# A change to a kernel

A Trainium2 kernel in Tile for eight cores. Each change is traced through the code before it is run; then its result is given, and at the end why.

## The inputs

From the reference program:

~~~python
D_MODEL = 1024
BATCH = 1
SEQ = 512
DEPTH = 2
N_MEM = 256
HEAD_DIM = 64
ROPE_DIM = HEAD_DIM // 4
ROPE_THETA = 500000.0
RMS_EPS = 1e-6
N_TOK_HEADS = 12
N_MEM_HEADS = 4
MIX_WIDTH = (N_TOK_HEADS + N_MEM_HEADS) * HEAD_DIM
MEM_Q = N_MEM_HEADS * HEAD_DIM
D_FF = ((8 * D_MODEL // 3 + 255) // 256) * 256
Q_BLOCK = 128
DSA_KV_RANK = 128
DSA_NOPE = HEAD_DIM - ROPE_DIM
IDX_HEADS = 8
IDX_DIM = 64
DSA_TOPK_MAX = 256
DSA_COLS = [N_TOK_HEADS * HEAD_DIM, DSA_KV_RANK, ROPE_DIM,
            IDX_HEADS * IDX_DIM, IDX_DIM, IDX_HEADS, MEM_Q]
NSA_GROUPS = 2
NSA_HPG = N_TOK_HEADS // NSA_GROUPS
CMP_LEN = 32
CMP_STRIDE = 16
CMP_HIDDEN = 128
SLC_LEN = 64
SLC_TOP_MAX = 16
WIN = 512
NSA_Q_BLOCK = 64
FORCE_SCORE = 1e9
NSA_KV = NSA_GROUPS * HEAD_DIM
NSA_COLS = [N_TOK_HEADS * HEAD_DIM, NSA_KV, NSA_KV, NSA_KV, NSA_KV, NSA_KV, NSA_KV,
            N_TOK_HEADS * 3, MEM_Q]
N_A = (DEPTH + 1) // 2
N_B = DEPTH // 2
kernel_name = "hybrid_dsa_nsa_memory_trunk"
def setup_float32(seed: int = 0) -> dict:
    key = jax.random.key(0)
    ks = jax.random.split(key, 24)
    def w(k, shape, fan_in):
        return jax.random.normal(k, shape, jnp.float32) * fan_in ** -0.5
    def gain(k, shape):
        return 1.0 + 0.02 * jax.random.normal(k, shape, jnp.float32)
    return {
        "x": jax.random.normal(ks[0], (BATCH, SEQ, D_MODEL), jnp.float32),
        "mem": jax.random.normal(ks[1], (BATCH, N_MEM, D_MODEL), jnp.float32),
        "attn_norm": gain(ks[2], (DEPTH, D_MODEL)),
        "mem_norm": gain(ks[3], (DEPTH, D_MODEL)),
        "ffn_norm": gain(ks[4], (DEPTH, D_MODEL)),
        "final_norm": gain(ks[5], (D_MODEL,)),
        "dsa_w_in": w(ks[6], (N_A, D_MODEL, sum(DSA_COLS)), D_MODEL),
        "dsa_ckv_norm": gain(ks[7], (N_A, DSA_KV_RANK)),
        "dsa_w_uk": w(ks[8], (N_A, DSA_KV_RANK, DSA_NOPE), DSA_KV_RANK),
        "dsa_w_uv": w(ks[9], (N_A, DSA_KV_RANK, HEAD_DIM), DSA_KV_RANK),
        "nsa_w_in": w(ks[10], (N_B, D_MODEL, sum(NSA_COLS)), D_MODEL),
        "nsa_cmp_pos_k": 0.1 * jax.random.normal(ks[11], (N_B, CMP_LEN, HEAD_DIM), jnp.float32),
        "nsa_cmp_pos_v": 0.1 * jax.random.normal(ks[12], (N_B, CMP_LEN, HEAD_DIM), jnp.float32),
        "nsa_cmp_k_w1": w(ks[13], (N_B, CMP_LEN * HEAD_DIM, CMP_HIDDEN), CMP_LEN * HEAD_DIM),
        "nsa_cmp_k_w2": w(ks[14], (N_B, CMP_HIDDEN, HEAD_DIM), CMP_HIDDEN),
        "nsa_cmp_v_w1": w(ks[15], (N_B, CMP_LEN * HEAD_DIM, CMP_HIDDEN), CMP_LEN * HEAD_DIM),
        "nsa_cmp_v_w2": w(ks[16], (N_B, CMP_HIDDEN, HEAD_DIM), CMP_HIDDEN),
        "mem_w_kv": w(ks[17], (DEPTH, D_MODEL, 2 * MEM_Q), D_MODEL),
        "w_o": w(ks[18], (DEPTH, MIX_WIDTH, D_MODEL), MIX_WIDTH),
        "ffn_w_in": w(ks[19], (DEPTH, D_MODEL, 2 * D_FF), D_MODEL),
        "ffn_w_down": w(ks[20], (DEPTH, D_FF, D_MODEL), D_FF),
    }
def setup_float32(seed=0):
    import zlib
    import numpy as np
    out = dict(_drawn_inputs(seed))
    spreads = {}
    factors = {'attn_norm': 2.761,
     'mem_norm': 8.0,
     'ffn_norm': 2.759,
     'final_norm': 7.303,
     'dsa_ckv_norm': 8.0,
     'nsa_cmp_pos_k': 8.0,
     'nsa_cmp_pos_v': 8.0}
    for name, (base, spread) in spreads.items():
        noise = np.random.default_rng([zlib.crc32(name.encode()), seed]).standard_normal(out[name].shape)
        drawn = base * np.exp(spread * noise) if base else spread * noise
        out[name] = __import__('jax').numpy.asarray(drawn.astype(out[name].dtype))
    for name, factor in factors.items():
        out[name] = (out[name] * factor).astype(out[name].dtype)
    return out
def setup_inputs():
    return {k: jnp.asarray(v).astype(jnp.bfloat16) for k, v in setup_float32(0).items()}
~~~

## The kernel

This version passes the check below. Parts that the changes do not touch are left out, as marked.

~~~python
import math
import numpy as np
import ml_dtypes
from concourse import mybir
import concourse.bass as bass
from concourse.kernels.custom_comms.mesh import tile_mesh_allgather_device, tile_mesh_alltoall_device
F32 = mybir.dt.float32
BF = mybir.dt.bfloat16
H16 = mybir.dt.float16
ACT = mybir.ActivationFunctionType
ALU = mybir.AluOpType
AX = mybir.AxisListType
GROUPS = [list(range(8))]
NEG = -1e30
EPS = 1e-6
def input_shard_spec():
    c = ("core_a", "core_b", "hbm")
    return {
        "mem_w_kv": (None, None, c),
        "ffn_w_down": (None, c, None),
    }
def _tables():
    inv = 500000.0 ** (-np.arange(0, 16, 2, dtype=np.float64) / 16)
    ang = np.arange(512, dtype=np.float64)[:, None] * inv[None, :]
    cos, sin = np.cos(ang), np.sin(ang)
    u = np.arange(64)
    tab = np.zeros((8, 128, 40), np.float32)
    for r in range(8):
        t = 128 * (u // 16) + 16 * r + (u % 16)
        for half in range(2):
# ... lines 31 to 36 left out
            v[:, 33] = t - 256 * half
    return tab
def kernel(tc, ins, outs):
    nc = tc.nc
    V, S, P, T, Y = nc.vector, nc.scalar, nc.gpsimd, nc.tensor, nc.sync
    pid = nc.partition_id()
    eye = np.eye(128, dtype=np.float32)
    d_tab = nc.inline_tensor(_tables(), name="tab")
    d_idf = nc.inline_tensor(eye, name="idf")
    rows = np.arange(768)
    ed = (rows[None, :] // 12 == np.arange(64)[:, None]).astype(ml_dtypes.bfloat16)
    en = (np.arange(384)[None, :] // 6 == np.arange(64)[:, None]).astype(ml_dtypes.bfloat16)
    d_ed = nc.inline_tensor(ed, name="ed")
    d_en = nc.inline_tensor(np.concatenate([en, en], 0), name="en")
    pos_row = np.concatenate([np.arange(512, dtype=np.float32), np.arange(32, dtype=np.float32) * 16 + 31])
    d_pos = nc.inline_tensor(np.tile(pos_row[None], (128, 1)), name="posr")
    with tc.sbuf_pool(name="sb", bufs=1) as sb, tc.sbuf_pool(name="rot", bufs=2) as rot, tc.sbuf_pool(name="rot3", bufs=3) as rot3, \
            tc.psum_pool(name="ps", bufs=2) as ps, tc.psum_pool(name="ps1", bufs=1) as ps1, \
            tc.tile_pool(name="dr", bufs=1, space=bass.MemoryType.DRAM) as dr:
        def ptile(tag, shape, dt=F32):
            return ps.tile(shape, dt, name=tag, tag=tag)
        def po(shape, dt=F32):
            return ps1.tile(shape, dt, name="o", tag="o")
        def px(shape, dt=F32):
            return ps1.tile(shape, dt, name="x", tag="x")
        def pt(shape, dt=F32):
            return ptile("t", shape, dt)
        def pS():
            return ptile("S", [128, 2, 512], F32)
        def sbt(name, shape, dt=F32, tag=None):
            return sb.tile(shape, dt, name=name, tag=tag or name)
        warm = sbt("warm", [1, 2])
        V.memset(warm[:], 0.0)
        S.activation(out=warm[:], in_=warm[:], func=ACT.Exp)
        xt = sbt("xt", [64, 1024], BF)
        idf = sbt("idf", [128, 128])
        gall = sbt("gall", [56, 128], BF)
        w0 = sbt("w0", [128, 8, 1828], BF, "win")
        win = ins["dsa_w_in"][0].rearrange("(k p) c -> p k c", p=128)
        def load_x(q, i):
            q.dma_start(out=xt[16 * i:16 * i + 16, :], in_=ins["x"][0][bass.ds(pid * 16 + 128 * i, 16), :])
        S.dma_start(out=idf[:], in_=d_idf[:])
        load_x(Y, 0)
        S.dma_start(out=gall[0:16, :], in_=ins["attn_norm"].rearrange("a (k p) -> (a k) p", p=128))
        load_x(Y, 1)
        load_x(S, 2)
        load_x(Y, 3)
        for kk in range(4):
            Y.dma_start(out=w0[:, 2 * kk:2 * kk + 2, 768:1496], in_=win[:, 2 * kk:2 * kk + 2, 768:1496])
        tab2 = sbt("tab2", [128, 40])
        S.dma_start(out=tab2[:], in_=d_tab[bass.ds(pid, 1)].rearrange("o u c -> (o u) c"))
        tab = tab2[0:64]
        memt = sbt("memt", [128, 2, 1024], BF, "part")
        Y.dma_start(out=memt[:], in_=ins["mem"][0].rearrange("(a p) d -> p a d", p=128))
        posr2 = sbt("posr2", [128, 544])
        Y.dma_start(out=posr2[:], in_=d_pos[:])
        wukv = sbt("wukv", [128, 112], BF)
        Y.dma_start(out=wukv[:, 0:48], in_=ins["dsa_w_uk"][0])
        Y.dma_start(out=wukv[:, 48:112], in_=ins["dsa_w_uv"][0])
        gck = sbt("gck", [64, 128], BF)
        Y.dma_start(out=gck[:], in_=ins["dsa_ckv_norm"][:, :].to_broadcast([64, 128]))
        Y.dma_start(out=gall[16:32, :], in_=ins["mem_norm"].rearrange("a (k p) -> (a k) p", p=128))
        Y.dma_start(out=gall[32:48, :], in_=ins["ffn_norm"].rearrange("a (k p) -> (a k) p", p=128))
        Y.dma_start(out=gall[48:56, :], in_=ins["final_norm"].rearrange("(k p) -> k p", p=128))
        wm = sbt("wm", [128, 2, 8, 64], BF)
        for l in range(2):
            Y.dma_start(out=wm[:, l], in_=ins["mem_w_kv"][l].rearrange("(k p) c -> p k c", p=128))
        Y.dma_start(out=w0[:, :, 0:768], in_=win[:, :, 0:768])
        Y.dma_start(out=w0[:, :, 1496:1752], in_=win[:, :, 1496:1752])
        edt = sbt("edt", [64, 768], BF)
        Y.dma_start(out=edt[:], in_=d_ed[:])
        ent = sbt("ent", [128, 384], BF)
        Y.dma_start(out=ent[:], in_=d_en[:])
        idb = sbt("idb", [128, 128], BF)
        V.tensor_copy(out=idb[:], in_=idf[:])
        idh = sbt("idh", [128, 128], H16)
        V.tensor_copy(out=idh[:], in_=idf[:])
        mh = sbt("mh", [128, 2])
        P.memset(mh[:], -0.5)
        onesb = sbt("onesb", [128, 1], BF)
        P.memset(onesb[:], 1.0)
        zb = sbt("zb", [128, 128], BF)
        P.memset(zb[:], 0.0)
        onesf = sbt("onesf", [64, 128])
        P.memset(onesf[:], 1.0)
        istk = sbt("istk", [128, 64], H16)
        V.tensor_tensor(out=istk[:], in0=idf[:, 0:64], in1=idf[:, 64:128], op=ALU.add)
        i2 = sbt("i2", [64, 128], H16)
        for half in range(2):
            P.tensor_copy(out=i2[:, 64 * half:64 * half + 64], in_=idf[0:64, 0:64])
        def rsqrt(out, v, n):
            P.tensor_tensor(out=out, in0=v, in1=mh[0:v.shape[0], 0:n], op=ALU.pow)
        cos16 = tab[:, 0:16]
        sin16 = tab[:, 16:32]
        def rope(eng, out, src, H, nm):
            t1 = sbt(nm + "a", [64, H, 16], F32)
            t2 = sbt(nm + "b", [64, H, 16], F32)
            cb = cos16.unsqueeze(1).to_broadcast([64, H, 16])
            s0 = sin16[:, 0:8].unsqueeze(1).to_broadcast([64, H, 8])
            s1 = sin16[:, 8:16].unsqueeze(1).to_broadcast([64, H, 8])
            eng.tensor_tensor(out=t1[:], in0=src[:, :, 0:16], in1=cb, op=ALU.mult)
            eng.tensor_tensor(out=t2[:, :, 0:8], in0=src[:, :, 8:16], in1=s0, op=ALU.mult)
            eng.tensor_tensor(out=t2[:, :, 8:16], in0=src[:, :, 0:8], in1=s1, op=ALU.mult)
            eng.tensor_tensor(out=out[:, :, 0:16], in0=t1[:], in1=t2[:], op=ALU.add)
        xps = pt([128, 8, 64], BF)
        for k in range(8):
            T.transpose(xps[:, k, :], xt[0:64, 128 * k:128 * k + 128], idb[0:64, 0:64])
        gps = pt([128, 16], BF)
        T.transpose(gps[:], gall[0:16, :], idb[0:16, 0:16])
        gT = sbt("gT", [128, 56])
        V.tensor_copy(out=gT[:, 0:16], in_=gps[:])
        def gbc(idx, n):
            return gT[:, idx * 8:idx * 8 + 8].unsqueeze(2).to_broadcast([128, 8, n])
        xgf = sbt("xgf", [128, 8, 64])
        V.tensor_tensor(out=xgf[:], in0=xps[:], in1=gbc(0, 64), op=ALU.mult)
        xhl = sbt("xhl", [128, 8, 128], BF)
        S.copy(out=xhl[:, :, 0:64], in_=xgf[:])
        V.tensor_tensor(out=xhl[:, :, 64:128], in0=xgf[:], in1=xhl[:, :, 0:64], op=ALU.subtract)
        ss0 = sbt("ss0", [64, 1])
        junk = sbt("junk", [128, 1024], BF)
        S.activation(out=junk[0:64, :], in_=xt[:], func=ACT.Square, accum_out=ss0[:])
        V.tensor_scalar(out=ss0[:], in0=ss0[:], scalar1=1.0 / 1024, scalar2=EPS, op0=ALU.mult, op1=ALU.add)
        rsqrt(ss0[:], ss0[:], 1)
        rs0 = ss0
        rs8 = sbt("rs8", [64, 1])
        V.tensor_scalar(out=rs8[:], in0=rs0[0:64, :], scalar1=0.125, scalar2=None, op0=ALU.mult)
        xT = sbt("xT0", [128, 8, 64], F32, "xr0")
        S.copy(out=xT[:], in_=xps[:])
        x16 = sbt("x16", [128, 8, 64], H16)
        V.tensor_copy(out=x16[:], in_=xgf[:])
        def comb(out, pst, n, nm):
            tmp = sbt(nm, [64, n])
            S.copy(out=tmp[:], in_=pst[64:128, 0:n])
            V.tensor_tensor(out=out, in0=pst[0:64, 0:n], in1=tmp[:], op=ALU.add)
        p1 = po([128, 216])
        for k in range(8):
            T.matmul(p1[:, 144:216], lhsT=xhl[:, k, :], rhs=w0[:, k, 1424:1496], start=k == 0, stop=k == 7)
# ... lines 174 to 176 left out
        comb(c1[:], p1[:], 216, "c1t")
        V.tensor_scalar(out=c1[:], in0=c1[:], scalar1=rs0[:], scalar2=None, op0=ALU.mult)
        rope(V, c1[:, 144:208].unsqueeze(1), c1[:, 144:208].unsqueeze(1), 1, "rki")
        ks = sbt("ks", [64, 2, 2, 64], H16)
        kin_ = c1[:, 144:208].unsqueeze(1).to_broadcast([64, 2, 64])
        S.copy(out=ks[:, 0], in_=kin_)
        V.tensor_tensor(out=ks[:, 1], in0=kin_, in1=ks[:, 0], op=ALU.subtract)
        kps = pt([128, 2, 64], H16)
        for a in range(2):
            T.transpose(kps[:, a, :], ks[:, a].rearrange("p a d -> p (a d)"), idh[0:64, 0:64])
        kiT = sbt("kiT", [128, 128], H16)
        V.tensor_copy(out=kiT[:], in_=kps[:].rearrange("p a t -> p (a t)"))
        kiAll = sbt("kiAll", [128, 8, 128], H16)
        tile_mesh_allgather_device(tc, kiAll[:], kiT[:], "R p f -> S p R f", replica_groups=GROUPS)
        gps2 = pt([128, 56], BF)
        T.transpose(gps2[:], gall[:], idb[0:56, 0:56])
        S.copy(out=gT[:, 16:56], in_=gps2[:, 16:56])
        ssm = sbt("ssm", [128, 2])
        for a in range(2):
            S.activation(out=junk[:], in_=memt[:, a, :], func=ACT.Square, accum_out=ssm[:, a:a + 1])
        rsm = sbt("rsm", [128, 2])
        P.tensor_scalar(out=rsm[:], in0=ssm[:], scalar1=1.0 / 1024, scalar2=EPS, op0=ALU.mult, op1=ALU.add)
        rsqrt(rsm[:], rsm[:], 2)
        Dm = sbt("Dm", [128, 2, 128], H16)
        for a in range(2):
            S.activation(out=Dm[:, a, :], in_=idf[:], func=ACT.Copy, scale=rsm[:, a:a + 1])
        memT = sbt("memT", [128, 8, 256], H16, "hA0")
        for kk in range(2):
            mp = pS()
            mpv = mp[:].rearrange("p s (k n) -> p (s k) n", n=256)
            for k in range(4):
                for a in range(2):
                    T.matmul(mpv[:, k, 128 * a:128 * a + 128], lhsT=memt[:, a, 128 * (4 * kk + k):128 * (4 * kk + k) + 128], rhs=Dm[:, a, :], start=True, stop=True)
            S.copy(out=memT[:, 4 * kk:4 * kk + 4, :], in_=mpv)
        wmg = sbt("wmg", [128, 8, 2, 64], H16)
        for l in range(2):
            P.tensor_tensor(out=wmg[:, :, l], in0=wm[:, l], in1=gbc(2 + l, 64), op=ALU.mult)
        sg = sbt("sg", [64, 8], H16)
        V.tensor_scalar(out=sg[:], in0=c1[:, 208:216], scalar1=0.0, scalar2=2.0, op0=ALU.is_ge, op1=ALU.mult)
        V.tensor_scalar(out=sg[:], in0=sg[:], scalar1=-1.0, scalar2=None, op0=ALU.add)
        wabs = sbt("wabs", [64, 8])
        V.scalar_tensor_tensor(out=wabs[:], in0=c1[:, 208:216], scalar=8 ** -0.5 * 64 ** -0.5, in1=sg[:], op0=ALU.mult, op1=ALU.mult)
        V.tensor_scalar(out=wabs[:], in0=wabs[:], scalar1=rs0[:], scalar2=None, op0=ALU.mult)
        p2 = px([128, 512])
        for k in range(8):
            T.matmul(p2[:], lhsT=xhl[:, k, :], rhs=w0[:, k, 912:1424], start=k == 0, stop=k == 7)
        qi = sbt("qi", [64, 8, 64])
        comb(qi[:].rearrange("p h d -> p (h d)"), p2[:], 512, "qit")
        rope(V, qi[:], qi[:], 8, "rqi")
        V.tensor_tensor(out=qi[:], in0=qi[:], in1=wabs[:].unsqueeze(2).to_broadcast([64, 8, 64]), op=ALU.mult)
        qs = sbt("qs", [64, 8, 2, 64], H16)
        S.copy(out=qs[:, :, 0, :], in_=qi[:])
        V.tensor_tensor(out=qs[:, :, 1, :], in0=qi[:], in1=qs[:, :, 0, :], op=ALU.subtract)
        qps = pt([128, 8, 64], H16)
        for h in range(8):
            T.transpose(qps[:, h, :], qs[:, h].rearrange("p a d -> p (a d)"), idh[0:64, 0:64])
        qiT = sbt("qiT", [128, 512], H16)
        S.copy(out=qiT[:], in_=qps[:].rearrange("p h d -> p (h d)"))
        wps = pt([128, 8])
        T.matmul(wps[:], lhsT=i2[:], rhs=sg[:], start=True, stop=True)
        wsel = sbt("wsel", [128, 4])
        for half in range(2):
            b = 64 * half
            V.tensor_copy(out=wsel[b:b + 64, :], in_=wps[b:b + 64, :].rearrange("p (a b) -> p a b", b=2)[:, :, half])
        Wd = sbt("Wd", [128, 4, 64], H16)
        V.tensor_tensor(out=Wd[:], in0=istk[:].unsqueeze(1).to_broadcast([128, 4, 64]), in1=wsel[:].unsqueeze(2).to_broadcast([128, 4, 64]), op=ALU.mult)
        ss2 = sbt("ss2", [64, 1])
        S.activation(out=junk[0:64, 0:128], in_=c1[:, 0:128], func=ACT.Square, accum_out=ss2[:])
        rs2 = sbt("rs2", [64, 1])
        V.tensor_scalar(out=rs2[:], in0=ss2[:], scalar1=1.0 / 128, scalar2=EPS, op0=ALU.mult, op1=ALU.add)
        rsqrt(rs2[:], rs2[:], 1)
        ckn = sbt("ckn", [64, 128], H16)
        V.scalar_tensor_tensor(out=ckn[:], in0=c1[:, 0:128], scalar=rs2[:], in1=gck[:], op0=ALU.mult, op1=ALU.mult)
        cps = pt([128, 64], H16)
        T.transpose(cps[:], ckn[:], idh[0:64, 0:64])
        ckT = sbt("ckT", [128, 64], H16)
        S.copy(out=ckT[:], in_=cps[:])
        kvp = po([64, 112])
        T.matmul(kvp[:], lhsT=ckT[:], rhs=wukv[:], start=True, stop=True)
        kv16 = sbt("kv16", [64, 128], H16)
        V.tensor_copy(out=kv16[:, 16:128], in_=kvp[:])
        rope(V, kv16[:, 0:64].unsqueeze(1), c1[:, 128:144].unsqueeze(1), 1, "rkr")
        kvt = pt([128, 64], H16)
        T.transpose(kvt[:], kv16[:], idh[0:64, 0:64])
        pay = sbt("pay", [128, 64], H16)
        S.copy(out=pay[:], in_=kvt[:])
        kvAll = sbt("kvAll", [128, 8, 64], H16)
        tile_mesh_allgather_device(tc, kvAll[:], pay[:], "R p f -> S p R f", replica_groups=GROUPS)
        mq = px([128, 256])
        for k in range(8):
            T.matmul(mq[:], lhsT=wmg[:, k].rearrange("p l c -> p (l c)"), rhs=memT[:, k, :], start=k == 0, stop=k == 7)
        kvm = sbt("kvm", [128, 256], H16)
        S.copy(out=kvm[:], in_=mq[:])
        kvmA = sbt("kvmA", [128, 8, 256], H16)
        tile_mesh_allgather_device(tc, kvmA[:], kvm[:], "R p f -> S p R f", replica_groups=GROUPS)
        cb = sbt("cb", [64, 512])
        V.tensor_scalar(out=cb[:], in0=posr2[0:64, 0:512], scalar1=tab[:, 32:33], scalar2=NEG, op0=ALU.is_gt, op1=ALU.mult)
        cb2 = sbt("cb2", [128, 256])
        V.tensor_scalar(out=cb2[:], in0=posr2[:, 0:256], scalar1=tab2[:, 33:34], scalar2=NEG, op0=ALU.is_gt, op1=ALU.mult)
        kin1 = kiAll[:, :, 0:64].rearrange("d r (i p) -> d i r p", i=4)
        kin2 = kiAll[:, :, 64:128].rearrange("d r (i p) -> d i r p", i=4)
        R = []
        lps = [pS(), pS()]
        for hp in range(4):
            lp = lps[hp // 2][:, hp % 2, :]
            T.matmul(lp, lhsT=qiT[:, 128 * hp:128 * hp + 128], rhs=kin1, start=True, stop=False)
            T.matmul(lp, lhsT=qiT[:, 128 * hp:128 * hp + 128], rhs=kin2, start=False, stop=True)
            r = rot3.tile([128, 2, 512], H16, name="R%d" % hp, tag="npT" if hp % 2 else "npp")
            S.activation(out=r[:, 0], in_=lp, func=ACT.Relu)
            V.scalar_tensor_tensor(out=r[:, 1], in0=lp, scalar=0.0, in1=r[:, 0], op0=ALU.max, op1=ALU.subtract)
            R.append(r)
        hps = [po([128, 256]), px([128, 256])]
        for half in range(2):
            b = 64 * half
            for hp in range(4):
                for a in range(2):
                    T.matmul(hps[half][b:b + 64, :], lhsT=Wd[:, hp, :], rhs=R[hp][:, a, 256 * half:256 * half + 256], start=hp + a == 0, stop=hp + a == 4)
        sc2 = sbt("sc2", [128, 256])
        for half in range(2):
            b = 64 * half
            V.tensor_tensor(out=sc2[b:b + 64, :], in0=hps[half][b:b + 64, :], in1=cb2[b:b + 64, :], op=ALU.add)
        sps = pt([64, 512])
        for hp in range(4):
# ... lines 300 to 302 left out
        S.copy(out=sp1[:], in_=sps[:])
        sc = cb
        P.tensor_tensor(out=sc[:], in0=sp1[:], in1=cb[:], op=ALU.add)
# ... lines 306 to 317 left out
        q16 = sbt("q16", [64, 1024], H16, "q16")
        S.activation(out=q16[:, 0:512], in_=p3[0:64, 0, :], func=ACT.Identity, scale=rs8[:])
        S.activation(out=q16[:, 512:1024], in_=p3[0:64, 1, :], func=ACT.Identity, scale=rs8[:])
        qh = q16[:, 0:768].rearrange("p (h d) -> p h d", d=64)
        rope(P, qh, qh, 12, "rq")
# ... lines 323 to 325 left out
        qT = sbt("qT", [64, 64, 12], H16)
        S.copy(out=qT[:], in_=qtp[:].rearrange("d h t -> d t h"))
        qTf = qT[:].rearrange("d t h -> d (t h)")
        def mem_values(l):
            vm = sbt("vm%d" % l, [128, 2, 4, 64], H16)
            vp = pt([128, 2, 4, 64], H16)
            for c in range(2):
                for h in range(4):
                    T.transpose(vp[:, c, h, :], kvmA[64 * l:64 * l + 64, 4 + h, 128 * c:128 * c + 128], idh[64 * l:64 * l + 64, 64 * l:64 * l + 64])
            S.copy(out=vm[:], in_=vp[:])
            return vm
        def stage_a(tile):
            subs, n, nr = tile["subs"], len(tile["subs"]), tile["rows"]
            sp = pS()
            tile["scores"](sp)
            mn = rot3.tile([128, 2, 2], F32, name="amn")
            for m, (off, nk) in enumerate(subs):
                if nk == 128 * tile["same"] and m:
                    continue
                if tile["same"]:
                    V.tensor_reduce(out=mn[0:nr, :, 0:n], in_=sp[0:nr, :, 0:n * nk].rearrange("p s (m k) -> p s m k", m=n), axis=AX.X, op=ALU.max, negate=True)
                else:
                    V.tensor_reduce(out=mn[0:nr, :, m], in_=sp[0:nr, :, off:off + nk], axis=AX.X, op=ALU.max, negate=True)
            pp = rot3.tile([128, 2, 512], H16, name="npp", tag="npp")
            ls = rot3.tile([128, 2, 2], F32, name="als")
            for s in range(2):
                for m, (off, nk) in enumerate(subs):
                    S.activation(out=pp[0:nr, s, off:off + nk], in_=sp[0:nr, s, off:off + nk], func=ACT.Exp, bias=mn[0:nr, s, m:m + 1], accum_out=ls[0:nr, s, m:m + 1])
            rl = rot3.tile([128, 2, 2], F32, name="arl")
            V.reciprocal(out=rl[0:nr, :, 0:n], in_=ls[0:nr, :, 0:n])
            if tile.get("gate") is not None:
                V.tensor_tensor(out=rl[0:nr, :, 0:n], in0=rl[0:nr, :, 0:n], in1=tile["gate"], op=ALU.mult)
            D = rot3.tile([128, 2, 2, 128], H16, name="nD", tag="nD")
            for s in range(2):
                for m in range(n):
                    if s:
                        S.activation(out=D[0:nr, s, m, 0:nr], in_=idh[0:nr, 0:nr], func=ACT.Copy, scale=rl[0:nr, s, m:m + 1])
                    else:
                        V.tensor_scalar(out=D[0:nr, s, m, 0:nr], in0=idh[0:nr, 0:nr], scalar1=rl[0:nr, s, m:m + 1], scalar2=None, op0=ALU.mult)
            tile["pp"], tile["D"] = pp, D
        def stage_b(tile):
            pp, D, nr = tile["pp"], tile["D"], tile["rows"]
            pT = rot3.tile([128, 2, 4, 128], H16, name="npT", tag="npT")
            for s in range(2):
                tp = pt([128, 4, 128])
                nb = 0
                for m, (off, nk) in enumerate(tile["subs"]):
                    for b in range(nk // 128):
                        T.matmul(tp[:, nb, 0:nr], lhsT=pp[0:nr, s, off + 128 * b:off + 128 * b + 128], rhs=D[0:nr, s, m, 0:nr], start=True, stop=True)
                        nb += 1
                (S.copy if s else V.tensor_copy)(out=pT[:, s, 0:nb, 0:nr], in_=tp[:, 0:nb, 0:nr])
            tile["pv"](pT)
            if "done" in tile:
                tile["done"]()
        def pipeline(tiles):
            prev = None
            for tile in tiles:
                if "before" in tile:
                    tile["before"]()
                stage_a(tile)
                if prev is not None:
                    stage_b(prev)
                prev = tile
            stage_b(prev)
        def mem_tile(l, qmv, oT, vm):
# ... lines 391 to 394 left out
            qm = sbt("qm%d" % l, [128, 4, 64], H16)
            S.copy(out=qm[b0:b0 + 64], in_=mt[b0:b0 + 64])
            def scores(sp):
                for h in range(4):
                    c = 64 * (h % 2)
                    T.matmul(sp[c:c + 64, h // 2, 0:256], lhsT=qm[b0:b0 + 64, h, :], rhs=kvmA[b0:b0 + 64, h, :], start=True, stop=True)
            def pv(pT):
                op = pt([128, 2, 128])
                for pr in range(2):
                    for c in range(2):
                        T.matmul(op[:, pr, :], lhsT=vm[:, c, 2 * pr:2 * pr + 2, :].rearrange("p a d -> p (a d)"), rhs=pT[:, pr, c, :], start=c == 0, stop=c == 1)
                for half in range(2):
                    b = 64 * half
                    S.copy(out=oT[b:b + 64, 6:8, :], in_=op[b:b + 64, :, b:b + 64])
            return {"subs": ((0, 256),), "same": 2, "rows": 128, "scores": scores, "pv": pv}
        oT0 = sbt("oT0", [128, 8, 64], H16)
        vm0 = mem_values(0)
        mt0 = mem_tile(0, q16[:, 768:1024], oT0, vm0)
        vm1 = mem_values(1)
        def gate(dst, src):
            P.tensor_copy(out=dst, in_=src)
# ... lines 416 to 418 left out
        def load_wo(l, after):
            w = sbt("wo%d" % l, [128, 8, 1024], BF, "wo")
            gate(w[0:1, 0, 0:1], after)
            Y.dma_start(out=w[:], in_=ins["w_o"][l].rearrange("(k p) c -> p k c", p=128))
            wo.append(w)
# ... lines 424 to 439 left out
        load_ffn(0, kvmA[0:1, 0, 0:1])
        wn = sbt("wn", [128, 8, 1828], BF, "win")
        wv = ins["nsa_w_in"][0].rearrange("(k p) c -> p k c", p=128)
        w1 = sbt("w1", [128, 2, 16, 128], BF)
        w2 = sbt("w2", [128, 2, 64], BF)
        pe = sbt("pe", [32, 2, 64], BF)
        gate(wn[0:1, 0, 768:769], kvmA[0:1, 0, 0:1])
        Y.dma_start(out=wn[:, :, 768:1572], in_=wv[:, :, 768:1572])
        for kv, nm in enumerate(("k", "v")):
            Y.dma_start(out=w2[:, kv, :], in_=ins["nsa_cmp_%s_w2" % nm][0])
            Y.dma_start(out=pe[:, kv, :], in_=ins["nsa_cmp_pos_%s" % nm][0])
        def load_w1(after):
            for kv in range(2):
                gate(w1[0:1, kv, 0, 0:1], after)
            for kv, nm in enumerate(("k", "v")):
                Y.dma_start(out=w1[:, kv], in_=ins["nsa_cmp_%s_w1" % nm][0].rearrange("(q p) h -> p q h", p=128))
        def load_wn(after):
            for c in (0, 1572):
                gate(wn[0:1, 0, c:c + 1], after)
            Y.dma_start(out=wn[:, :, 0:768], in_=wv[:, :, 0:768])
            Y.dma_start(out=wn[:, :, 1572:1828], in_=wv[:, :, 1572:1828])
        HS = (slice(0, 32), slice(32, 64))
        def rstd(sq, n, nm):
            sp = px([64, 1])
            for k in range(8):
                T.matmul(sp[0:n, :], lhsT=sq[:, k, :], rhs=onesb[:], start=k == 0, stop=k == 7)
            rs = sbt(nm + "rs", [64, 1])
            V.tensor_scalar(out=rs[0:n, :], in0=sp[0:n, :], scalar1=1.0 / 1024, scalar2=EPS, op0=ALU.mult, op1=ALU.add)
            rsqrt(rs[0:n, :], rs[0:n, :], 1)
            return rs
        def gained(out, xT, gi):
            V.tensor_tensor(out=out, in0=xT, in1=gbc(gi, 32), op=ALU.mult)
        def warmup(src, rhs, n):
            wp = pt([64, 512])
            m = src.shape[-1]
            for _ in range(n):
                T.matmul(wp[0:m, :], lhsT=src, rhs=rhs, start=True, stop=True)
        def mix(l, h, oT, xin):
            pp = px([128, 8, 32])
            for m in range(8):
                for kk in range(8):
                    T.matmul(pp[:, m, :], lhsT=wo[l][:, kk, 128 * m:128 * m + 128], rhs=oT[:, kk, HS[h]], start=kk == 0, stop=kk == 7)
            nm = "f%d%d" % (l, h)
            xa = sbt(nm + "xa", [128, 8, 32], F32, "xa%d" % h)
            V.tensor_tensor(out=xa[:], in0=xin, in1=pp[:], op=ALU.add)
            sq = sbt(nm + "sq", [128, 8, 32], BF, "nsq%d" % h)
            S.activation(out=sq[:], in_=xa[:], func=ACT.Square)
            xg = sbt(nm + "xg", [128, 8, 32], F32, "nxg%d" % h)
            gained(xg[:], xa[:], 4 + l)
            rs = rstd(sq, 32, nm)
            dg = sbt(nm + "dg", [32, 32], F32, "fdg%d" % h)
            V.tensor_scalar(out=dg[:], in0=idf[0:32, 0:32], scalar1=rs[0:32, :], scalar2=None, op0=ALU.mult)
            bps = px([128, 32])
            T.matmul(bps[:], lhsT=onesf[0:32, :], rhs=dg[:], start=True, stop=True)
            hT = sbt(nm + "h", [128, 8, 32], BF, "fh%d" % h)
            V.tensor_tensor(out=hT[:], in0=xg[:], in1=bps[:].unsqueeze(1).to_broadcast([128, 8, 32]), op=ALU.mult)
            hA = sbt("hA%d%d" % (l, h), [128, 8, 8, 32], BF, "hA%d" % h)
            tile_mesh_allgather_device(tc, hA[:].rearrange("p r k t -> p r (k t)"), hT[:].rearrange("p k t -> p (k t)"), "R p f -> S p R f", replica_groups=GROUPS)
            return xa, hA
        def ffn_send(l, h, hA):
            a = sbt("a%d%d" % (l, h), [128, 3, 256], BF, "ffa%d" % h)
            for c in range(3):
                n = 128 if c < 2 else 96
                gp = pS()
                for gu in range(2):
                    for k in range(8):
                        T.matmul(gp[0:n, gu, 0:256], lhsT=wg[l][:, gu, k, 128 * c:128 * c + n], rhs=hA[:, :, k, :], start=k == 0, stop=k == 7)
                th = rot.tile([128, 256], F32, name="fth")
                S.activation(out=th[0:n, :], in_=gp[0:n, 0, 0:256], func=ACT.Tanh, scale=0.5)
                s1 = rot.tile([128, 256], F32, name="fs1")
                V.scalar_tensor_tensor(out=s1[0:n, :], in0=th[0:n, :], scalar=1.0, in1=gp[0:n, 0, 0:256], op0=ALU.add, op1=ALU.mult)
                V.scalar_tensor_tensor(out=a[0:n, c, :], in0=s1[0:n, :], scalar=0.5, in1=gp[0:n, 1, 0:256], op0=ALU.mult, op1=ALU.mult)
            part = sbt("part%d%d" % (l, h), [128, 8, 8, 32], BF, ("part", "part2")[h])
            for mm in range(4):
                dp = (px if mm % 2 else po)([128, 2, 256])
                for q in range(2):
                    m = 2 * mm + q
                    for c in range(3):
                        n = 128 if c < 2 else 96
                        T.matmul(dp[:, q, :], lhsT=wd[l][0:n, c, 128 * m:128 * m + 128], rhs=a[0:n, c, :], start=c == 0, stop=c == 2)
                src = dp[:].rearrange("p q (s u) -> p s q u", u=32)
                (S.copy if mm % 2 else V.tensor_copy)(out=part[:, :, 2 * mm:2 * mm + 2, :], in_=src)
            rcv = sbt("rcv%d%d" % (l, h), [128, 8, 256], BF, ("rcv", "rcv2")[h])
            tile_mesh_alltoall_device(tc, rcv[:], part[:].rearrange("p s m u -> p s (m u)"), replica_groups=GROUPS)
            return part, rcv
        def ffn_recv(l, h, xa, part, rcv):
            if h and not l:
                warmup(part[:, 0, 0, :], wd[l][:, 0, 0:512], 12)
            yp = pt([128, 8, 32])
            for r in range(8):
                T.matmul(yp[:].rearrange("p k t -> p (k t)"), lhsT=idb[:], rhs=rcv[:, r, :], start=r == 0, stop=r == 7)
            xb = sbt("xb%d%d" % (l, h), [128, 8, 32], F32, "xb%d" % h)
            V.tensor_tensor(out=xb[:], in0=xa[:], in1=yp[:], op=ALU.add)
            return xb
        Vd = sbt("Vd", [128, 4, 2, 64], H16)
        vN = sbt("vN", [128, 4, 8, 16], H16)
        P.tensor_copy(out=vN[64:128], in_=kvAll[64:128].rearrange("d r (i p) -> d i r p", i=4))
        vp = pt([128, 4, 64], H16)
        for i in range(4):
            T.transpose(vp[:, i], vN[64:128, i].rearrange("d r p -> d (r p)"), idh[64:128, 64:128])
        S.copy(out=Vd[:], in_=vp[:].unsqueeze(2).to_broadcast([128, 4, 2, 64]))
        kn = kvAll[0:64].rearrange("d r (i p) -> d i r p", i=4)
        OO = []
        mc0 = sbt("mc0", [64, 128], BF)
        V.tensor_scalar(out=mc0[:], in0=posr2[0:64, 0:128], scalar1=tab[:, 32:33], scalar2=NEG, op0=ALU.is_gt, op1=ALU.mult)
        st = [None, None]
        def dsa_tile(iis):
            subs = []
            off = 0
            for i in iis:
                subs.append((off, 128 * i + 128))
                off += 128 * i + 128
            def scores(sp):
                for s in range(2):
                    for i, (o, nk) in zip(iis, subs):
                        cols = slice(192 * i + 96 * s, 192 * i + 96 * s + 96)
                        T.matmul(sp[0:96, s, o:o + nk], lhsT=qTf[:, cols], rhs=kn[:, 0:i + 1], start=True, stop=False)
                        T.matmul(sp[0:96, s, o:o + nk], lhsT=edt[:, cols], rhs=Mb[:, 0:nk] if i else mc0[:], start=False, stop=True)
            def pv(pT):
                if iis[0] % 2 == 0:
                    OO.append(po([128, 2, 2, 96]))
                for s in range(2):
                    n = 0
                    for i in iis:
                        for b in range(i + 1):
                            T.matmul(OO[i // 2][:, i % 2, s, :], lhsT=Vd[:, b].rearrange("p a d -> p (a d)"), rhs=pT[:, s, n, 0:96], start=b == 0, stop=b == i)
                            n += 1
            return {"subs": tuple(subs), "same": iis[0] + 1 if len(iis) == 1 else 0, "rows": 96, "scores": scores, "pv": pv}
        def dsa_half(h):
            Of = OO[h][:].rearrange("p a s n -> p (a s n)")
            for par in range(2):
                b = 64 * par
                src = Of[b:b + 64, :].rearrange("d (t hp q) -> d hp t q", hp=6, q=2)[:, :, :, par]
                (S.copy if par else V.tensor_copy)(out=oT0[b:b + 64, 0:6, HS[h]], in_=src)
            st[h] = mix(0, h, oT0, xT[:, :, HS[h]])
        pipeline([dsa_tile((0,)), mt0])
        mvp = pt([64, 128])
        T.matmul(mvp[:], lhsT=idf[64:128, 64:128], rhs=m8[64:128, :], start=True, stop=True)
        mg = sbt("mg", [64, 128])
        V.tensor_tensor(out=mg[:], in0=mvp[:], in1=m8[0:64, ::-1], op=ALU.max)
        thr = sbt("thr", [64, 1])
        V.tensor_reduce(out=thr[:], in_=mg[:], axis=AX.X, op=ALU.min)
        V.tensor_scalar(out=thr[:], in0=thr[:], scalar1=-1e29, scalar2=None, op0=ALU.max)
        Mb = sbt("Mb", [64, 512], BF)
        V.tensor_scalar(out=Mb[:], in0=sc[:], scalar1=thr[:], scalar2=NEG, op0=ALU.is_lt, op1=ALU.mult)
# ... lines 585 to 590 left out
        for h in range(2):
            pr.append(ffn_send(0, h, st[h][1]))
            if h:
                load_wo(1, pr[1][1][0:1, 0, 0:1])
                load_ffn(1, pr[1][1][0:1, 0, 0:1])
            else:
                load_wn(pr[0][1][0:1, 0, 0:1])
        xb = [ffn_recv(0, h, st[h][0], *pr[h]) for h in range(2)]
        rc = sbt("rc", [128, 2, 8, 10], H16)
        for kv in range(2):
            for half in range(2):
                pp = pt([128, 32], BF)
                T.transpose(pp[64 * half:64 * half + 64, :], pe[:, kv, :], idb[0:32, 0:32])
                for ab in range(2):
                    S.copy(out=rc[64 * half:64 * half + 64, kv, :, 8 + ab],
                           in_=pp[64 * half:64 * half + 64, :].rearrange("d (ab p h) -> d ab p h", ab=2, h=2)[:, ab, :, half])
        mcb = sbt("mcb", [128, 544], BF)
        V.tensor_scalar(out=mcb[:], in0=posr2[:], scalar1=tab2[:, 32:33], scalar2=NEG, op0=ALU.is_gt, op1=ALU.mult)
        hn = sbt("hn", [128, 8, 64], H16)
        sq1 = sbt("sq1", [128, 8, 64], BF)
        for h in range(2):
            gained(hn[:, :, HS[h]], xb[h][:], 1)
            S.activation(out=sq1[:, :, HS[h]], in_=xb[h][:], func=ACT.Square)
        rs1 = rstd(sq1, 64, "n1")
        rsq = sbt("rsq", [64, 1])
        V.tensor_scalar(out=rsq[:], in0=rs1[:], scalar1=0.125, scalar2=None, op0=ALU.mult)
        rsg = sbt("rsg", [64, 1])
        V.tensor_scalar(out=rsg[:], in0=rs1[:], scalar1=0.5, scalar2=None, op0=ALU.mult)
        def proj(dst, lo, n):
            for k in range(8):
                T.matmul(dst, lhsT=hn[:, k, :], rhs=wn[:, k, lo:lo + n], start=k == 0, stop=k == 7)
# ... lines 622 to 624 left out
        cdup = sbt("cdup", [64, 4, 2, 64], H16)
        S.activation(out=cdup[:], in_=kp[0:64, 0, 0:256].rearrange("p (a d) -> p a d", d=64).unsqueeze(2).to_broadcast([64, 4, 2, 64]), func=ACT.Copy, scale=rs1[:])
        nk16 = sbt("nk16", [64, 512], H16)
        V.tensor_scalar(out=nk16[:, 0:256], in0=kp[0:64, 0, 256:512], scalar1=rs1[:], scalar2=None, op0=ALU.mult)
        S.activation(out=nk16[:, 256:512], in_=kp[0:64, 1, 0:256], func=ACT.Copy, scale=rs1[:])
        gsb = sbt("gsb", [64, 36])
        S.activation(out=gsb[:], in_=kp[0:64, 1, 256:292], func=ACT.Tanh, scale=rsg[:])
        ct = pt([128, 2, 2, 64], H16)
        for kv in range(2):
            for g in range(2):
                T.transpose(ct[:, kv, g, :], cdup[:, 2 * kv + g].rearrange("p a d -> p (a d)"), idh[0:64, 0:64])
        for kv in range(2):
            for half in range(2):
                b = 64 * half
                src = ct[b:b + 64, kv].rearrange("d g (i p h) -> d p (g i) h", i=4, h=2)[:, :, :, half]
                (S.copy if half else V.tensor_copy)(out=rc[b:b + 64, kv, :, 0:8], in_=src)
        ap_ = px([128, 2, 2, 10])
        for kv in range(2):
            for ab in range(2):
                for q in range(8):
                    T.matmul(ap_[:, kv, ab, :], lhsT=w1[:, kv, 8 * ab + q, :], rhs=rc[:, kv, q, :], start=q == 0, stop=q == 7)
        AB = sbt("AB", [128, 2, 2, 10])
        V.tensor_copy(out=AB[:], in_=ap_[:])
        ABA = sbt("ABA", [128, 8, 40], F32, "qit")
        tile_mesh_allgather_device(tc, ABA[:], AB[:].rearrange("p a b c -> p (a b c)"), "R p f -> S p R f", replica_groups=GROUPS)
        bia = sbt("bia", [128, 2])
        V.tensor_tensor(out=bia[:], in0=AB[:, :, 0, 8], in1=AB[:, :, 1, 9], op=ALU.add)
        kv4 = nk16[:].rearrange("p (b x h d) -> p b x h d", b=2, x=2, d=64)[:, :, 0]
        t1 = sbt("rk1", [64, 2, 2, 16])
        t2 = sbt("rk2", [64, 2, 2, 16])
        def b4(ap, n):
            return ap.unsqueeze(1).unsqueeze(1).to_broadcast([64, 2, 2, n])
        V.tensor_tensor(out=t1[:], in0=kv4[:, :, :, 0:16], in1=b4(cos16, 16), op=ALU.mult)
        V.tensor_tensor(out=t2[:, :, :, 0:8], in0=kv4[:, :, :, 8:16], in1=b4(sin16[:, 0:8], 8), op=ALU.mult)
        V.tensor_tensor(out=t2[:, :, :, 8:16], in0=kv4[:, :, :, 0:8], in1=b4(sin16[:, 8:16], 8), op=ALU.mult)
        V.tensor_tensor(out=kv4[:, :, :, 0:16], in0=t1[:], in1=t2[:], op=ALU.add)
        kt = pt([128, 4, 64], H16)
        for b in range(4):
            T.transpose(kt[:, b, :], nk16[:, 128 * b:128 * b + 128], idh[0:64, 0:64])
        pay1 = sbt("pay1", [128, 4, 64], H16)
        V.tensor_copy(out=pay1[:], in_=kt[:])
        kvA = sbt("kvA", [128, 8, 256], H16, "rcv")
        tile_mesh_allgather_device(tc, kvA[:], pay1[:].rearrange("p b t -> p (b t)"), "R p f -> S p R f", replica_groups=GROUPS)
        V.tensor_scalar(out=gsb[:], in0=gsb[:], scalar1=0.5, scalar2=0.5, op0=ALU.mult, op1=ALU.add)
        gd = dr.tile([2, 384, 3], F32, name="gd")
        for g in range(2):
# ... lines 671 to 680 left out
        S.activation(out=nq[:, 768:1024], in_=qp[0:64, 1, 256:512], func=ACT.Copy, scale=rsq[:])
        S.activation(out=nqv[:, 0], in_=qp[0:64, 0, 0:384].rearrange("p (j d) -> p j d", d=64), func=ACT.Copy, scale=rsq[:])
        S.activation(out=nqv[:, 1, 0:2], in_=qp[0:64, 0, 384:512].rearrange("p (j d) -> p j d", d=64), func=ACT.Copy, scale=rsq[:])
        S.activation(out=nqv[:, 1, 2:6], in_=qp[0:64, 1, 0:256].rearrange("p (j d) -> p j d", d=64), func=ACT.Copy, scale=rsq[:])
# ... lines 685 to 687 left out
        V.tensor_copy(out=nqr[:], in_=nq[:, 0:768])
        rope(V, nqr[:].rearrange("p (h d) -> p h d", d=64), nq[:, 0:768].rearrange("p (h d) -> p h d", d=64), 12, "rnq")
        qTn = []
        for nm, src in (("qTr", nqr), ("qTc", nq)):
# ... lines 692 to 711 left out
        OG = []
        def nsa_score(dst, g, i, br):
            b0 = 64 * g
            cols = slice(96 * i, 96 * i + 96)
            T.matmul(dst, lhsT=qTr[b0:b0 + 64, cols], rhs=kvn[b0:b0 + 64, 2 * br, 0:i + 1], start=True, stop=False)
            T.matmul(dst[:, 128 * i:128 * i + 128], lhsT=ent[b0:b0 + 64, cols], rhs=mcb[b0:b0 + 64, 128 * i:128 * i + 128], start=False, stop=True)
        def nsa_pv(pT, s, n, g, i, br):
            for b in range(i + 1):
                T.matmul(OG[i // 2][:, g, i % 2, :], lhsT=Vn[:, br, b, g].rearrange("p a d -> p (a d)"), rhs=pT[:, s, n + b, 0:96], start=br + b == 0, stop=br == 1 and b == i)
        def nsa_pair(i):
            nk = 128 * i + 128
            def scores(sp):
                for g in range(2):
                    for br in range(2):
                        nsa_score(sp[0:96, g, nk * br:nk * br + nk], g, i, br)
            def pv(pT):
                if i == 0:
                    OG.append(po([128, 2, 2, 96]))
                for g in range(2):
                    for br in range(2):
                        nsa_pv(pT, g, br * (i + 1), g, i, br)
            return {"subs": ((0, nk), (nk, nk)), "same": i + 1, "rows": 96, "scores": scores, "pv": pv, "gate": grow[:, :, i, 1:3]}
        def nsa_tile(g, i):
            nk = 128 * i + 128
            def scores(sp):
                for br in range(2):
                    nsa_score(sp[0:96, br, 0:nk], g, i, br)
            def pv(pT):
                if g == 0 and i == 2:
                    OG.append(po([128, 2, 2, 96]))
                for br in range(2):
                    nsa_pv(pT, br, 0, g, i, br)
            return {"subs": ((0, nk),), "same": i + 1, "rows": 96, "scores": scores, "pv": pv, "gate": grow[:, g, i, 1:3].unsqueeze(2)}
# ... lines 745 to 755 left out
        V.tensor_tensor(out=gx[:], in0=pf, in1=pf, op=ALU.mult)
        V.tensor_scalar(out=gx[:], in0=gx[:], scalar1=0.044715, scalar2=1.0, op0=ALU.mult, op1=ALU.add)
        V.tensor_tensor(out=gx[:], in0=gx[:], in1=pf, op=ALU.mult)
        S.activation(out=gx[:], in_=gx[:], func=ACT.Tanh, scale=math.sqrt(2 / math.pi))
        gy = sbt("gy", [128, 2, 2, 31], H16)
        V.scalar_tensor_tensor(out=gy[:].rearrange("p a g c -> p (a g c)"), in0=gx[:], scalar=1.0, in1=pf, op0=ALU.add, op1=ALU.mult)
# ... lines 762 to 795 left out
        def cmp_T(ph):
            tcp = pt([31, 8, 96], H16)
            for a in range(8):
                T.transpose(tcp[:, a, :], ph[:, a, :], idh[0:96, 0:96])
            S.copy(out=pcT[:].rearrange("p g i n -> p (g i) n"), in_=tcp[:])
        st1 = [None, None]
        oS = sbt("oS", [128, 1, 6, 64], F32, "xhl")
        def nsa_evac(h):
            for par in range(2):
                b = 64 * par
                for g in range(2):
                    src = OG[h][b:b + 64, g].rearrange("d a n -> d (a n)").rearrange("d (t hp q) -> d hp t q", hp=3, q=2)[:, :, :, par]
                    (S.copy if par else V.tensor_copy)(out=oS[b:b + 64, 0, 3 * g:3 * g + 3, HS[h]], in_=src)
        def nsa_half(h):
            oc = px([128, 2, 192])
            for g in range(2):
                T.matmul(oc[:, g], lhsT=vcd[:, g].rearrange("p a d -> p (a d)"),
                         rhs=pcT[:, g, 2 * h:2 * h + 2, :].rearrange("p a n -> p (a n)"), start=True, stop=True)
            for par in range(2):
                b = 64 * par
                for g in range(2):
                    src = oc[b:b + 64, g].rearrange("d (t hp q) -> d hp t q", hp=3, q=2)[:, :, :, par]
                    hs = (slice(b, b + 64), slice(3 * g, 3 * g + 3), HS[h])
                    V.tensor_tensor(out=oT1[hs], in0=oS[hs[0], 0, hs[1], hs[2]], in1=src, op=ALU.add)
            st1[h] = mix(1, h, oT1, xb[h][:])
# ... lines 821 to 826 left out
        def fin():
            nsa_evac(1)
            nsa_half(1)
# ... lines 830 to 851 left out
~~~

## The check

Each version is built for the chip and then run in the instruction-level simulator with its race detector on. The run must end, and the outputs must be finite and agree with the reference within bounds. A version can fail by a data race, a semaphore race, a deadlock, NaN or inf, wrong values, a read of memory that it has not written, or a refusal by the build. The simulator fills memory that was never written with NaN and refuses most reads of bytes that still belong to an earlier tile. Tile gives a tile its slot at its first write; tiles of one tag take their slots in the order in which the code first writes them, while other ready work may be reordered; a deadlock over slots is found when the kernel is built.

## Change 1, to the kernel above

~~~diff
--- before.py
+++ after.py
@@ -111,21 +111,19 @@
         V.tensor_copy(out=idb[:], in_=idf[:])
         idh = sbt("idh", [128, 128], H16)
         V.tensor_copy(out=idh[:], in_=idf[:])
-        mh = sbt("mh", [128, 2])
+        mh = sbt("mh", [128, 1])
         P.memset(mh[:], -0.5)
         onesb = sbt("onesb", [128, 1], BF)
         P.memset(onesb[:], 1.0)
-        zb = sbt("zb", [128, 128], BF)
-        P.memset(zb[:], 0.0)
-        onesf = sbt("onesf", [64, 128])
-        P.memset(onesf[:], 1.0)
+        ones128 = sbt("ones128", [128, 128], BF)
+        P.memset(ones128[:], 1.0)
         istk = sbt("istk", [128, 64], H16)
         V.tensor_tensor(out=istk[:], in0=idf[:, 0:64], in1=idf[:, 64:128], op=ALU.add)
         i2 = sbt("i2", [64, 128], H16)
         for half in range(2):
             P.tensor_copy(out=i2[:, 64 * half:64 * half + 64], in_=idf[0:64, 0:64])
         def rsqrt(out, v, n):
-            P.tensor_tensor(out=out, in0=v, in1=mh[0:v.shape[0], 0:n], op=ALU.pow)
+            P.tensor_tensor(out=out, in0=v, in1=mh[0:v.shape[0], 0:1].to_broadcast([v.shape[0], n]), op=ALU.pow)
         cos16 = tab[:, 0:16]
         sin16 = tab[:, 16:32]
         def rope(eng, out, src, H, nm):
@@ -482,20 +480,34 @@
             nm = "f%d%d" % (l, h)
             xa = sbt(nm + "xa", [128, 8, 32], F32, "xa%d" % h)
             V.tensor_tensor(out=xa[:], in0=xin, in1=pp[:], op=ALU.add)
+            n = 256 + 64 * h
+            hT = sbt(nm + "h", [128, n], BF, "fh%d" % h)
+            gained(hT[:, 0:256].rearrange("p (k t) -> p k t", t=32), xa[:], 4 + l)
+            if h:
+                S.copy(out=hT[:, 256:288], in_=rsn[l][:])
+                V.tensor_tensor(out=hT[:, 288:320], in0=rsn[l][:], in1=hT[:, 256:288], op=ALU.subtract)
+            hA = sbt("hA%d%d" % (l, h), [128, 8, n], BF, "hA%d" % h)
+            tile_mesh_allgather_device(tc, hA[:], hT[:], "R p f -> S p R f", replica_groups=GROUPS)
             sq = sbt(nm + "sq", [128, 8, 32], BF, "nsq%d" % h)
             S.activation(out=sq[:], in_=xa[:], func=ACT.Square)
-            xg = sbt(nm + "xg", [128, 8, 32], F32, "nxg%d" % h)
-            gained(xg[:], xa[:], 4 + l)
-            rs = rstd(sq, 32, nm)
-            dg = sbt(nm + "dg", [32, 32], F32, "fdg%d" % h)
-            V.tensor_scalar(out=dg[:], in0=idf[0:32, 0:32], scalar1=rs[0:32, :], scalar2=None, op0=ALU.mult)
-            bps = px([128, 32])
-            T.matmul(bps[:], lhsT=onesf[0:32, :], rhs=dg[:], start=True, stop=True)
-            hT = sbt(nm + "h", [128, 8, 32], BF, "fh%d" % h)
-            V.tensor_tensor(out=hT[:], in0=xg[:], in1=bps[:].unsqueeze(1).to_broadcast([128, 8, 32]), op=ALU.mult)
-            hA = sbt("hA%d%d" % (l, h), [128, 8, 8, 32], BF, "hA%d" % h)
-            tile_mesh_allgather_device(tc, hA[:].rearrange("p r k t -> p r (k t)"), hT[:].rearrange("p k t -> p (k t)"), "R p f -> S p R f", replica_groups=GROUPS)
-            return xa, hA
+            sp = px([128, 32])
+            for k in range(8):
+                T.matmul(sp[:], lhsT=ones128[:], rhs=sq[:, k, :], start=k == 0, stop=k == 7)
+            rs = sbt(nm + "rs", [128, 32], F32, "frs%d" % h)
+            V.tensor_scalar(out=rs[:], in0=sp[:], scalar1=1.0 / 1024, scalar2=EPS, op0=ALU.mult, op1=ALU.add)
+            rsqrt(rs[:], rs[:], 32)
+            hv = hA[:, :, 0:256].rearrange("p r (k t) -> p r k t", t=32)
+            if h:
+                rsA = sbt("rsA%d" % l, [128, 8, 32], F32, "sc2")
+                tile_mesh_allgather_device(tc, rsA[:], rs[:], "R p f -> S p R f", replica_groups=GROUPS)
+                rs0A = sbt("rs0A%d" % l, [128, 8, 32], F32, "cb2")
+                V.tensor_tensor(out=rs0A[:], in0=hA[:, :, 256:288], in1=hA[:, :, 288:320], op=ALU.add)
+                rsv[l] = [rs0A[:], rsA[:]]
+            else:
+                rsn[l] = rs
+            return xa, hv
+        rsn = [None, None]
+        rsv = [None, None]
         def ffn_send(l, h, hA):
             a = sbt("a%d%d" % (l, h), [128, 3, 256], BF, "ffa%d" % h)
             for c in range(3):
@@ -504,11 +516,15 @@
                 for gu in range(2):
                     for k in range(8):
                         T.matmul(gp[0:n, gu, 0:256], lhsT=wg[l][:, gu, k, 128 * c:128 * c + n], rhs=hA[:, :, k, :], start=k == 0, stop=k == 7)
-                th = rot.tile([128, 256], F32, name="fth")
-                S.activation(out=th[0:n, :], in_=gp[0:n, 0, 0:256], func=ACT.Tanh, scale=0.5)
-                s1 = rot.tile([128, 256], F32, name="fs1")
-                V.scalar_tensor_tensor(out=s1[0:n, :], in0=th[0:n, :], scalar=1.0, in1=gp[0:n, 0, 0:256], op0=ALU.add, op1=ALU.mult)
-                V.scalar_tensor_tensor(out=a[0:n, c, :], in0=s1[0:n, :], scalar=0.5, in1=gp[0:n, 1, 0:256], op0=ALU.mult, op1=ALU.mult)
+                rb = rsv[l][h][0:n]
+                gr = rot.tile([128, 8, 32], F32, name="fgr")
+                V.tensor_tensor(out=gr[0:n], in0=gp[0:n, 0, 0:256].rearrange("p (r t) -> p r t", t=32), in1=rb, op=ALU.mult)
+                th = rot.tile([128, 8, 32], F32, name="fth")
+                S.activation(out=th[0:n], in_=gr[0:n], func=ACT.Tanh, scale=0.5)
+                ur = sbt("fur%d%d%d" % (l, h, c), [128, 8, 32], F32, "fur")
+                V.tensor_tensor(out=ur[0:n], in0=gp[0:n, 1, 0:256].rearrange("p (r t) -> p r t", t=32), in1=rb, op=ALU.mult)
+                V.scalar_tensor_tensor(out=gr[0:n], in0=th[0:n], scalar=1.0, in1=gr[0:n], op0=ALU.add, op1=ALU.mult)
+                V.scalar_tensor_tensor(out=a[0:n, c, :].rearrange("p (r t) -> p r t", t=32), in0=gr[0:n], scalar=0.5, in1=ur[0:n], op0=ALU.mult, op1=ALU.mult)
             part = sbt("part%d%d" % (l, h), [128, 8, 8, 32], BF, ("part", "part2")[h])
             for mm in range(4):
                 dp = (px if mm % 2 else po)([128, 2, 256])
~~~

### Trace

1. The hunks in order.
 - Constants: `mh` shrinks from [128, 2] to [128, 1]. `zb` and `onesf` go. `ones128` [128, 128] BF is added.
 - `rsqrt`: the exponent becomes `mh[0:v.shape[0], 0:1].to_broadcast([v.shape[0], n])`, on `P`.
 - `mix`: `hT` becomes [128, 256] or [128, 320] (tags `fh0`, `fh1`), and `hA` becomes [128, 8, 256] or [128, 8, 320] (`hA0`, `hA1`). The gather moves before the norm. `sp` [128, 32] uses tag `x`, and `rs` [128, 32] F32 uses `frs%d`. For h=1 there is a second gather into `rsA` (tag `sc2`), and `rs0A` is built (tag `cb2`). The result `hv` is a view.
 - Lists `rsn` and `rsv` are added after `mix`.
 - `ffn_send`: `gr` (rot, `fgr`) and `ur` (`fur`) appear, with multiplication by `rsv[l][h]`. `s1` goes.

2. Constants. Does any printed line still read `zb` or `onesf`? `onesf` was read only in the removed `bps` matmul, and `zb` by no printed line. `onesb` stays, and `rstd` for `n1` reads it. Whether an omitted line names `zb` or `onesf` is not visible and is not guessed at.

3. `rsqrt`. The calls have n=1 (`ss0`, `rs2`, `rstd`), n=2 (`rsm`) and n=32 (the new one). With v = `rs[:]`, v.shape[0] is 128, so the exponent is [128, 1] stretched to [128, 32], and `P.memset(mh[:], -0.5)` wrote all of it. All three operands are in SBUF, so the Trainium skill's rule that GpSimd cannot reach PSUM is kept: `sp` is first moved to `rs` by `V.tensor_scalar`. Input and output coincide element for element, as in the older calls.

4. `mix(0, 0)`. n = 256. `gained(hT[:, 0:256]...)` writes all 256 columns as (k, t), with `xa` times `gbc(4, 32)`, columns 32..39 of `gT`. Those are rows 32..39 of `gall`, the `ffn_norm` of layer 0. The gather sends 128x256 BF into `hA` [128, 8, 256], the same bytes as before. The tag `hA0` held `memT`, also 4096 bytes per partition, whose last printed reads are the `mq` matmuls.

5. The sum of squares. `T.matmul(sp[:], lhsT=ones128[:], rhs=sq[:, k, :], ...)` has K=128, M=128, N=32. Each output row m holds the sum over p of sq[p, k, t], added over k=0..7, with start on k=0 and stop on k=7. So every partition holds the full sum for token t. The output takes 128 bytes of one bank. Tag `x` has one slot: `pp` is released by the `xa` add, after which `sp` may be written, and the `tensor_scalar` releases `sp`. No later line of `mix` needs `pp`, so there is no slot cycle.

6. `mix(0, 1)`. n = 320. Columns 0..255 come from `gained`, 256..287 from `S.copy(... rsn[l][:])`, and 288..319 from the subtraction. That is 256+32+32 = 320, so the gather reads no unwritten byte. Could `rsn[0]` still be None? `OO[1]` shares the single slot of tag `o` with `OO[0]`, whose readers are the copies in `dsa_half(0)`. Half 0 is likely traced before `OO[1]` is written, hence before half 1. `rsn[0]` is then `f00rs`.

7. The high and low parts. BF(rs) plus BF(rs - BF(rs)) leaves an error of about 2^-17 relative. `rs0A = hA[:, :, 256:288] + hA[:, :, 288:320]` is F32 [128, 8, 32], indexed (core, token), and is the same on all partitions because `rs` is. `rsA` comes from the F32 gather of [128, 32], 128 bytes per partition, as many as `pay` has. An F32 gather already exists in `ABA`. `rsv[0] = [rs0A, rsA]` maps h=0 and h=1 correctly.

8. Tags `sc2` and `cb2`. Is an old tenant still read after `mix(0, 1)`? `cb2` is last read, in the printed lines, by the two adds that make `sc2`. `sc2` feeds the selection, partly omitted, which lies before the tiles; the later printed threshold code reads `m8` and `sc`, and `sc` is `cb`, tag `cb`. [128, 8, 32] F32 is 1024 bytes per partition, the same as [128, 256] F32. For l=1, `rsA1` and `rs0A1` wait for the readers of l=0, which are the `ffn_send(0, ...)` multiplies traced earlier. A gather into a reused tag is also what `ABA` in `qit` does, but the helper's source is not printed, so its internal semaphores remain unseen.

9. The view `hv`. `hA[:, :, 0:256].rearrange("p r (k t) -> p r k t", t=32)` has core stride n (256 or 320), k stride 32 and unit t. `hA[:, :, k, :]` is [128, 8, 32], so 256 moving columns in (r, t) order. Row 320·r + 32k + t never reaches the extra 64 columns. Every dimension after the first stays inside one partition, which is what the Trainium skill requires of an operand.

10. `ffn_send` at c=0, 1, 2: n = 128, 128, 96. `rb = rsv[l][h][0:n]`; is `rsv[0]` set when `ffn_send(0, 0)` is traced? The printed loop `for h in range(2): pr.append(ffn_send(0, h, st[h][1]))` follows the tile work, and lines 585 to 590 in between are omitted. The same must hold for `ffn_send(1, 0)` after `fin`'s `nsa_half(1)`; that call is in omitted lines. A None subscript there would stop the build, but no printed line shows one.

11. Arithmetic there. `gr = g·rs`, `th = tanh(gr/2)`, then `(th+1)·gr` in place, and `a = 0.5·that·ur` with `ur = u·rs`. This is silu(g·rs)·(u·rs), since a per-token scale commutes with the matmul over d. The columns (r, t) of `gp` match `rb`. Rounding x·g to BF instead of x·g·rs has the same relative size.

12. Operand rules. Each `V` instruction has at most one PSUM input: `gp[..., 0, ...]` with `rb`, then `gp[..., 1, ...]` with `rb`. The two fused multiplies read only SBUF. All start at partition 0, so no quadrant mismatch arises. `S.activation` reads `gr` before the in-place rewrite on `V`; `V` needs `th`, so that rewrite waits through a true dependency.

13. Slots. `fur` has one slot: `ur` of c=1 is first written after the last multiply of c=0, which is earlier in code. `fgr` and `fth` have two. `gp` (tag `S`, two slots) now waits for `rb`, which comes from `mix(0, 1)`, traced earlier and needing nothing from `ffn_send`. No ring is found. For l=1, `frs0` waits for the copy and the subtraction in `mix(0, 1)`, both earlier.

14. Space. Additions: `fh1` 128, `hA1` 1024, `frs` 256, `fur` 1024. Removals: `onesf` 512, `nxg` 2048, `fdg` 256. `fgr` replaces `fs1`. The net is about -384 bytes before padding, if no omitted line uses `nxg`.

15. Weighing. No printed line gives a fault. The riskiest new access is the multiply by `rsv[l][0]`, whose bytes arrive through the columns 256..319 of the second half's gather; it is closed by `V.tensor_tensor(out=rs0A[:], ...)` and the tracing order. The residue is the unseen: uses of `zb` or `onesf`, the place of `ffn_send(1, 0)`, and two extra gathers in the helper. The forecast is a pass.

Verdict before the run: it passes the check (chance of passing: 77 in 100).

### Result

The version passed the check.

## Why change 1 passed

A near version produced NaN or inf:

~~~text
concourse.bass_interp.WorkerFailure: Worker process crashed during simulation: 3 (exit code 1)
Worker 3 raised bass_rust.NonfiniteError: f01h_911 has 128 nan elements, 0.3125%
~~~

From that version to this one:

~~~diff
--- before.py
+++ after.py
@@ -485,5 +485,6 @@
             gained(hT[:, 0:256].rearrange("p (k t) -> p k t", t=32), xa[:], 4 + l)
             if h:
-                S.copy(out=hT[:, 256:320].bitcast(F32), in_=rsn[l][:])
+                S.copy(out=hT[:, 256:288], in_=rsn[l][:])
+                V.tensor_tensor(out=hT[:, 288:320], in0=rsn[l][:], in1=hT[:, 256:288], op=ALU.subtract)
             hA = sbt("hA%d%d" % (l, h), [128, 8, n], BF, "hA%d" % h)
             tile_mesh_allgather_device(tc, hA[:], hT[:], "R p f -> S p R f", replica_groups=GROUPS)
@@ -498,7 +499,9 @@
             hv = hA[:, :, 0:256].rearrange("p r (k t) -> p r k t", t=32)
             if h:
-                rsA = sbt("rsA%d" % l, [128, 8, 32], F32, "rsA")
+                rsA = sbt("rsA%d" % l, [128, 8, 32], F32, "sc2")
                 tile_mesh_allgather_device(tc, rsA[:], rs[:], "R p f -> S p R f", replica_groups=GROUPS)
-                rsv[l] = [hA[:, :, 256:320].bitcast(F32), rsA[:]]
+                rs0A = sbt("rs0A%d" % l, [128, 8, 32], F32, "cb2")
+                V.tensor_tensor(out=rs0A[:], in0=hA[:, :, 256:288], in1=hA[:, :, 288:320], op=ALU.add)
+                rsv[l] = [rs0A[:], rsA[:]]
             else:
                 rsn[l] = rs
~~~

The easiest place to break was moving half 0's `rs` inside the bf16 payload of half 1's gather. The near version wrote fp32 bits there: `S.copy(out=hT[:, 256:320].bitcast(F32), in_=rsn[l][:])`.

Each fp32 then occupies two bf16 columns. The low one holds the low 16 bits of the mantissa, which can match a bf16 NaN pattern although the fp32 number is finite.

The message fits this. `f01h` is the name of `hT` for l=0, h=1. It holds 128 × 320 = 40960 elements, and 128 of them are 0.3125%, as many as one column. Because `lhsT=ones128[:]` gives every partition the same `rs`, one unlucky token likely fills one column on all 128 partitions. The simulator tests each operand in the dtype of the view through which it is read, and the gather reads `hT[:]` with no bitcast, so as bf16.

The passing version stores numbers instead: `S.copy(out=hT[:, 256:288], in_=rsn[l][:])` and the `ALU.subtract` residue in columns 288 to 319. Both are finite bf16 values, all 320 columns are written before the gather, and the `ALU.add` into `rs0A` rebuilds the scale to about 2^-17 relative. `rsv[l][h]` then serves the multiplies in `ffn_send`. The near fault would likely be harmless on a chip if the bytes move unchanged; not run.

The trace in hindsight. Steps 6 and 7 decided it: 256 + 32 + 32 = 320 columns written, and the high and low parts rebuild `rs`. Step 7 gave the precision but did not ask whether raw fp32 bits in a bf16 tile would pass, the risk the near run shows.

Step 14's -384 bytes recounts: 128 + 1024 + 256 + 1024 = 2432 added, against 512 + 2048 + 256 = 2816 removed.

The pass settles the doubts on omitted uses of `zb` and `onesf`, on the place of `ffn_send(1, 0)` and on the two extra gathers, for this simulator run. Steps 6, 8 and 10 leaned on lines left out; step 6 inferred the order of the halves from the single slot of tag `o`.

To carry over. When fp32 values ride in a bf16 tile, check whether each half-word is a finite bf16 number wherever an instruction or a DMA reads it through a bf16 view; a high part plus a residue passed here where a `bitcast` did not.
